# A change to a kernel

A Trainium2 kernel in raw Bass. Each change is traced through the code before it is run; then its result is given, and at the end why.

## The inputs

From the reference program:

~~~python
D_MODEL = 1024
BATCH = 1
SEQ = 256
DEPTH = 1
NSA_HEADS = 8
NSA_KV_GROUPS = 2
NSA_HPG = NSA_HEADS // NSA_KV_GROUPS
NSA_HEAD_DIM = 64
CMP_BLOCK = 32
CMP_STRIDE = 16
CMP_HIDDEN = 256
SLC_BLOCK = 64
SLC_COUNT = 16
WINDOW = 512
Q_BLOCK = 128
ROPE_THETA = 500000.0
ROPE_DIM = NSA_HEAD_DIM // 4
RET_HEADS = 4
RET_HEAD_DIM = 128
RET_CHUNK = 128
RET_ROT_BASE = 10000.0
MLP_HIDDEN = 4 * D_MODEL
NORM_EPS = 1e-6
NEG = -1e30
BIG = 1e30
NSA_Q_W = NSA_HEADS * NSA_HEAD_DIM
NSA_KV_W = NSA_KV_GROUPS * NSA_HEAD_DIM
RET_W = RET_HEADS * RET_HEAD_DIM
IN_SIZES = (NSA_Q_W, NSA_KV_W, NSA_KV_W, NSA_KV_W, NSA_KV_W, NSA_KV_W, NSA_KV_W, 3 * NSA_HEADS,
            RET_W, RET_W, RET_W, RET_W, D_MODEL, D_MODEL)
IN_WIDTH = sum(IN_SIZES)
MEM_LEN = 256
EPS = 1e-6
CHUNK = 64
SSD_D_INNER = D_MODEL
SSD_HEAD_DIM = 64
SSD_HEADS = SSD_D_INNER // SSD_HEAD_DIM
SSD_GROUPS = 2
SSD_STATE = 128
SSD_CONV = 4
SSD_CONV_CH = SSD_D_INNER + 2 * SSD_GROUPS * SSD_STATE
DT_MIN = 1e-3
def setup_inputs(seed=0):
    out = dict(first_inputs(seed))
    for name, value in second_inputs(seed + 1).items():
        if name != "x":
            out[name + "_2"] = value
    return out
def setup_inputs(seed=0):
    import zlib
    import numpy as np
    out = dict(_drawn_inputs(seed))
    spreads = {}
    factors = {'norm_mix': 2.808,
     'cmp_pos_k': 8.0,
     'cmp_pos_v': 2.811,
     'norm_mix_2': 2.838,
     'ssd_conv_b_2': 4.543,
     'ssd_norm_2': 5.445,
     'gla_b_a_2': 8.0,
     'gla_norm_2': 8.0,
     'norm_xattn_2': 8.0,
     'norm_mem_2': 8.0,
     'norm_ffn_2': 12.1,
     'norm_final_2': 8.011,
     'ssd_D_2': 8.0}
    for name, (base, spread) in spreads.items():
        noise = np.random.default_rng([zlib.crc32(name.encode()), seed]).standard_normal(out[name].shape)
        drawn = base * np.exp(spread * noise) if base else spread * noise
        out[name] = __import__('jax').numpy.asarray(drawn.astype(out[name].dtype))
    for name, factor in factors.items():
        out[name] = (out[name] * factor).astype(out[name].dtype)
    return out
~~~

## The kernel

This version passes the check below. Parts that the changes do not touch are left out, as marked.

~~~python
import math
from collections import deque, namedtuple
from contextlib import ExitStack
import numpy as np
import concourse.bass as bass
import concourse.mybir as mybir
F32 = mybir.dt.float32
F32R = mybir.dt.float32r
I32 = mybir.dt.int32
ALU = mybir.AluOpType
ACT = mybir.ActivationFunctionType
AX = mybir.AxisListType
P = 128
D = 1024
EPS = 1e-6
NEG = -1e30
RAW = 4
PARTS = 5
TILE = 1024
ROOM = 28100
NEVER = 1 << 30
# ... lines 22 to 26 left out
SEMS = (
    "x00", "x01", "x10", "x11", "gain", "ident", "consts", "decay", "cols", "rows", "pos", "w1k", "w1v", "w2k", "w2v", "wa2", "mem", "out",
    "pe", "hi", "lo",
    "act_step", "dve_step", "pool_step",
# ... lines 31 to 37 stand in the diff
    "px_max", "px", "mk_hi", "mk_lo", "mv_hi", "qx_hi", "pxT_hi", "ox_hi", "last_row", "before", "last_sum", "out_act", "out_rows",
)
Group = namedtuple("Group", "bank at use")
class Tile:
    def __init__(self, i, srcs, k, n, raw, h, l):
# ... lines 43 to 49 stand in the diff
    for name, n in sizes.items():
        out[name] = (at, n)
        at += n
    return out, at
# ... lines 54 to 57 left out
def chunks(v, n):
    return v.rearrange("p (c n) -> p c n", c=n)
class Room:
    def __init__(self, tensor, at):
        self.tensor, self.at = tensor, at
# ... lines 63 to 66 left out
def build(nc, a, out):
    with ExitStack() as ctx:
        def sbuf(name, shape, dt=F32):
            return ctx.enter_context(nc.sbuf_tensor(name, shape, dt))
        raws, parts = sbuf("raws", [P, RAW, TILE]), sbuf("parts", [P, PARTS, 2, TILE], F32R)
        consts, cols = sbuf("consts", [P, offsets(CONSTS)[1]]), sbuf("cols", [P, offsets(COLS)[1]])
        rows, posi = sbuf("rows", [P, offsets(ROWS)[1]]), sbuf("posi", [P, 2], I32)
        x, big = sbuf("x", [P, 2, D]), sbuf("big", [P, 2, D])
        w2k, w2v, wa2 = sbuf("w2k", [P, 2, 2, 64]), sbuf("w2v", [P, 2, 64]), sbuf("wa2", [80, 512])
        ident_, junk, half, ssq = sbuf("ident", [P, P]), sbuf("junk", [P, D]), sbuf("half", [P, 16]), sbuf("ssq", [P, 256])
# ... lines 77 to 81 left out
        room_r = sbuf("room_r", [P, ROOM], F32R)
        psum = ctx.enter_context(nc.psum_tensor("ps", [P, 8, 512], F32))
        s = {n: ctx.enter_context(nc.semaphore("s_" + n)) for n in SEMS}
        landed = [ctx.enter_context(nc.semaphore(f"s_landed{i}")) for i in range(RAW)]
        taken = [ctx.enter_context(nc.semaphore(f"s_taken{b}")) for b in range(8)]
# ... lines 87 to 92 left out
        upper, after = const("upper"), const("after")
        def f32(at, n):
            return room[:, at:at + n]
        def pair(at, c):
            return [room_r[:, at + i * 256 * c:at + (i + 1) * 256 * c].rearrange("p (c n) -> p c n", c=c)
# ... lines 98 to 108 left out
        sums = [[[stat(1) for _ in range(2)] for _ in range(2)] for _ in sq_of]
# ... lines 110 to 124 left out
        half_of = lambda g: slice(64 * g, 64 * g + 64)
# ... lines 126 to 139 left out
        k_parts = [room_r[:, at_sig1 + i:at_sig1 + i + 512].rearrange("p (b n) -> p b n", b=2) for i in (3072, 3584)]
# ... lines 141 to 158 left out
        w1v = f32(4096, 4096).rearrange("p (j n) -> p j n", j=16)
        rqT, rkT = (chunks(r1.take(1024), 4) for _ in range(2))
        RS = chunks(rqk_all[:, 0:1536], 4)
        decay = chunks(const("decay"), 4)
# ... lines 163 to 173 stand in the diff
        craw = chunks(r2.take(3108), 12)
        cv = chunks(r2.take(3072), 12)
        cw = col("conv_w").rearrange("p (c k) -> p c k", k=4)
# ... lines 177 to 183 left out
        cs, sel = room_r[:, 8448:8704], room_r[:, 8704:8720]
# ... lines 185 to 223 left out
        mv = [room_r[:, i:i + 2048].rearrange("p (t n) -> p t n", t=2) for i in (at_sig, 14336)]
        qx = chunks(room_r[:, at_sig + 2048:at_sig + 4096], 8)
        qx_rest = [chunks(room_r[:, i:i + 512], 2) for i in (at_a1, at_a1 + 512, at_sig + 4096, at_sig + 4608)]
        px = f32(12288, 2048).rearrange("p (t h n) -> p t h n", t=2, h=4)
        pxT = [room_r[:, i:i + 2048].rearrange("p (h m n) -> p h m n", h=4, m=2) for i in (0, 2048)]
        oxT = pair(4096, 8)
        xm, xden = stat(8), stat(8)
        mixT = [pair(8192, 8), pair(12288, 8)]
        gain_of = {u: gain2 if u == MIX2 else col(norm_gain[u]) for u in norm_gain}
# ... lines 233 to 239 stand in the diff
            count, uses, fifo, seen = 0, [0] * 8, deque(range(8)), {}
            def need(sem, n):
                if seen.get(id(sem), 0) < n:
                    seen[id(sem)] = n
                    e.wait_ge(sem, n)
# ... lines 245 to 261 left out
            def done(inst):
                nonlocal count
                count += 1
                inst.then_inc(s["pe"], 1)
                return count
            def ends(inst, name, b):
                where[name] = Group(b, done(inst), uses[b])
                fifo.append(b)
            def weight(src, k, n, paired=False):
                i, slot = len(tiles), len(loaded) % RAW
                raw = raws[:, slot, 0:k * n].rearrange("p (k n) -> p k n", k=k)
                h, l = (parts[:, i % PARTS, j, 0:k * n].rearrange("p (k n) -> p k n", k=k) for j in range(2))
                if paired:
                    srcs = [(raw[64 * g:64 * g + 64], src[64 * k * g:64 * k * (g + 1), :].rearrange("(k p) n -> p k n", p=64))
                            for g in range(2)]
                else:
                    srcs = [(raw, src.rearrange("(k p) n -> p k n", p=P))]
                t = Tile(i, srcs, k, n, raw, h, l)
                t.slot, t.before = slot, loaded[-RAW] if len(loaded) >= RAW else None
# ... lines 281 to 286 stand in the diff
                h, l = (parts[:, i % PARTS, j, 0:TILE].rearrange("p (k n) -> p k n", k=4) for j in range(2))
                t = Tile(i, [], 4, 256, chunks(w_sums[len(made) % 2], 4), h, l)
                t.sums, of.sums = of, t
                of.raw, of.h, of.l = (v.rearrange("p k (f n) -> p (k f) n", f=2)[:, 1:4, :] for v in (of.raw, of.h, of.l))
                tiles.append(t)
                made.append(t)
                t.nth_sums = len(made)
                return t
            def group(ps, pairs):
                for i, (l, r) in enumerate(pairs):
                    last = e.matmul(ps, l, r, start=i == 0, stop=i == len(pairs) - 1)
                return last
            def fm(name, w, c0, cn, hT, ready, first=0, paired=False):
                K = w.shape[0] // P
                for q0 in range(256 * first, cn, 256):
                    nb = min(256, cn - q0)
                    own = [weight(w[k0 * P:(k0 + 4) * P, c0 + q0:c0 + q0 + nb], 4, nb, paired) for k0 in range(0, K, 4)]
                    b = bank()
                    for c in range(0, nb, P):
                        ps = psum[:, b, 2 * c:2 * c + 256]
                        for k in range(K):
                            t = own[k // 4]
                            need(s["lo"], t.i + 1)
                            ready(k)
                            wh, wl = (v[:, k % 4, c:c + P] for v in (t.h, t.l))
                            e.matmul(ps, wh, hT[0][:, k, :], start=k == 0, stop=False)
                            e.matmul(ps, wh, hT[1][:, k, :], start=False, stop=False)
                            last = e.matmul(ps, wl, hT[0][:, k, :], start=False, stop=k == K - 1)
                            if c + P >= nb and k % 4 == 3 and k < K - 1:
                                t.release = done(last)
# ... lines 317 to 319 left out
                    own[-1].release = count
                    yield
            def tm(name, w, c0, cn, hT, ready, ahead=False, first=0, depths=None):
                K = w.shape[0] // P
                depths = depths or [2] * (K // 2)
                for b0 in range(512 * first, cn, 512):
                    nb = min(512, cn - b0)
                    own = [bank(), bank()]
                    tile_at = lambda k0, deep: weight(w[k0 * P:(k0 + deep) * P, c0 + b0:c0 + b0 + nb], deep, nb)
                    asked = None
                    k0 = 0
                    for deep, next_deep in zip(depths, depths[1:] + [0]):
                        w_ = asked or tile_at(k0, deep)
                        asked = None
                        need(s["lo"], w_.i + 1)
                        for t in range(2):
                            ps, tok = psum[:, own[t], 0:nb], slice(t * P, t * P + P)
                            for k in range(k0, k0 + deep):
                                ready(k, t)
                                wh, wl = w_.h[:, k - k0, :], w_.l[:, k - k0, :]
                                e.matmul(ps, hT[0][:, k, tok], wh, start=k == 0, stop=False)
                                e.matmul(ps, hT[0][:, k, tok], wl, start=False, stop=False)
                                last = e.matmul(ps, hT[1][:, k, tok], wh, start=False, stop=k == K - 1)
                            if not next_deep:
                                ends(last, (name, b0 // 512, t), own[t])
                        w_.release = done(last) if next_deep else count
                        k0 += deep
                        if ahead and next_deep:
                            asked = tile_at(k0, next_deep)
# ... lines 349 to 396 left out
            def lead(first, hT, ready):
                own = [bank() for _ in first]
                for k0 in (0, 4):
                    for (name, q, w, c0), b in zip(first, own):
                        w_ = weight(w[k0 * P:(k0 + 4) * P, c0 + 256 * q:c0 + 256 * q + 256], 4, 256)
                        need(s["lo"], w_.i + 1)
                        for c in (0, P):
                            ps = psum[:, b, 2 * c:2 * c + 256]
                            for k in range(k0, k0 + 4):
                                ready(k)
                                wh, wl = (v[:, k % 4, c:c + P] for v in (w_.h, w_.l))
                                e.matmul(ps, wh, hT[0][:, k, :], start=k + c == 0, stop=False)
                                e.matmul(ps, wh, hT[1][:, k, :], start=False, stop=False)
                                last = e.matmul(ps, wl, hT[0][:, k, :], start=False, stop=k == 7 and c == P)
                            if c and k0:
                                ends(last, (name, q), b)
                                w_.release = count
                            elif c:
                                w_.release = done(last)
# ... lines 416 to 514 left out
            def scores(p):
                t, i = divmod(p, 4)
                nk = P * (t + 1)
                need(s["qk"], 2)
# ... lines 519 to 553 left out
            def turn_r(name, src, t):
                need(s["r_rot"], 4 * t + 2 * (name == "rkT") + 2)
                turn((name, t), [src[:, t, h * P:h * P + P] for h in range(4)])
# ... lines 557 to 561 left out
            def ret_out(t):
                b = bank()
                out_of(*(("RS", h) for h in range(4)), ("rv", 0, 0), ("rv", 0, 1))
                for h in range(4):
                    pairs = [(RS[:, h, t * P:t * P + P], rv[:, 0, h * P:h * P + P])]
                    if t:
                        pairs.append((RS[:, h, 256:384], rv[:, 1, h * P:h * P + P]))
# ... lines 569 to 578 left out
            for p in range(8):
# ... lines 580 to 589 left out
                else:
                    where["pv", p] = Group(None, done(last), None)
# ... lines 592 to 606 left out
            run(fm(("first", 0), a["w_proj_a"][0], 0, D, nsaT, lambda k: out_of(("O", 0), ("O", 1)), paired=True),
                fm(("second", 0), a["w_proj_b"][0], 0, D, retT, lambda k: out_of(("retT", 0), ("retT", 1))))
            residual(MLP, "wo", tm("wo", a["w_out"][0], 0, D, mixT[0], mixed_ready(0)))
            def mlp(u, n, up, w_down):
                own = [bank() for _ in range(4)]
                sums_in = {}
                def product(ps, left, right, first=False, over=False):
                    for (lh, rh), begins, ends_ in (((0, 0), first, False), ((0, 1), False, False), ((1, 0), False, over)):
                        last = e.matmul(ps, left[lh], right[rh], start=begins, stop=ends_)
                    return last
                def down_by_sums(q):
                    first, over = q == by_sums[u][0], q == by_sums[u][-1]
                    if first:
                        sums_in.update({i: bank() for i in range(2)})
                    low, high = slice(0, 256), slice(256, 512)
                    c12, c11, c21 = psum[:, own[0], low], psum[:, own[0], high], psum[:, own[1], high]
                    p6, p5, p7, p1 = (psum[:, sums_in[i], c] for i in range(2) for c in (low, high))
                    w_ = weight(w_down[256 * q:256 * q + 256, 0:512], 2, 512)
                    sums = weight_sums(w_)
                    u11, u21, u12, u22 = ([v[:, k, t * P:t * P + P] for v in ups[q % 4]] for k in range(2) for t in range(2))
                    s3, s1, s2, s4 = ([v[:, i, :] for v in us[nth_sums[u][q] % 4]] for i in range(4))
                    w11, w22, w21 = ([v[:, i, :] for v in (w_.h, w_.l)] for i in range(3))
# ... lines 629 to 635 stand in the diff
                    product(p6, s2, t2, first)
                    last = product(p5, s1, t1, False, over)
                    if over:
                        ends(last, ("product", u, 0), sums_in[0])
# ... lines 640 to 657 stand in the diff
                            ends(last, (("down", u), h, t), own[2 * h + t])
# ... lines 659 to 670 stand in the diff
                                        own, n)
                down(n - 3, 1)
                if u == 0:
                    where["tail", MIX2] = Group(None, count, None)
# ... lines 675 to 679 left out
            def last_outputs(last_tiles, own, n):
                need(s["upT"], 16 + n)
                last_own = bank()
                for t, c, ps in ((0, slice(0, 512), psum[:, own[2], :]), (1, slice(0, 256), psum[:, own[3], 0:256]),
                                 (1, slice(256, 512), psum[:, last_own, 0:256])):
                    tok, alone = slice(t * P, t * P + P), c.start == 256
                    for q, w_ in last_tiles:
                        need(s["lo"], w_.i + 1)
                        for k in range(2):
                            wh, wl, (uh, ul) = w_.h[:, k, c], w_.l[:, k, c], ups[q % 4]
                            e.matmul(ps, uh[:, k, tok], wh, start=alone and q == n - 3 and k == 0, stop=False)
                            e.matmul(ps, uh[:, k, tok], wl, start=False, stop=False)
                            last = e.matmul(ps, ul[:, k, tok], wh, start=False, stop=q == n - 1 and k == 1)
# ... lines 693 to 696 left out
                for _, w_ in last_tiles:
                    w_.release = count
            wu = a["w_up"][0]
            after_residual(MLP, "wo", [("up", q, wu, 0) for q in range(2)])
            ups_of = fm("up", wu, 0, 4096, xT, x_ready(MLP), first=2)
# ... lines 702 to 704 left out
            mlp(0, 16, up_relu2, a["w_down"][0])
            w2 = a["w_in_2"][0]
            after_residual(MIX2, ("down", 0), [("cv", q, w2, 1024) for q in range(2)])
            convs = fm("cv", w2, 1024, 1536, xT, x_ready(MIX2), first=2)
# ... lines 709 to 711 left out
            fill = chain(tm("z", w2, 0, 1024, xT, x_ready(MIX2)), fm("gq", w2, 2576, 512, xT, x_ready(MIX2)),
                         fm("gk", w2, 3088, 512, xT, x_ready(MIX2)), tm("gv", w2, 3600, 1024, xT, x_ready(MIX2)),
                         tm("r", w2, 4624, 1024, xT, x_ready(MIX2)), fm("sig2", w2, 5664, 2048, xT, x_ready(MIX2)),
                         fm(("first", 1), a["w_up_ssd_2"][0], 0, D, yT, lambda k: need(s["yT"], 4)))
# ... lines 716 to 752 left out
            def diag(t, q):
# ... lines 754 to 763 left out
                if q % 2 == 0:
                    where["diag", t, q] = Group(None, done(last), None)
# ... lines 766 to 864 left out
            for h in range(4):
# ... lines 866 to 868 left out
                for t in range(2):
                    tok = slice(t * P, t * P + P)
# ... lines 871 to 908 left out
        def scalar(e):
# ... lines 910 to 916 left out
            def round_tile():
                nonlocal hi
                t = tiles[hi]
                if t.nth_sums:
                    e.wait_ge(s["w_sums"], t.nth_sums)
                else:
                    e.wait_ge(landed[t.slot], t.load)
                if gives_back(hi):
                    e.wait_ge(s["pe"], gives_back(hi))
                e.activation(t.h, t.raw, ACT.Copy).then_inc(s["hi"], 1)
# ... lines 927 to 953 left out
            def sum_of(v, t, q, u):
# ... lines 955 to 959 left out
                e.activation(junk[:, h:h + 512], v[:, t, 512 * q:512 * q + 512], ACT.Square, accum_out=sums[sq_of[u]][t][q],
                             scale=1 / 32).then_inc(s["sumsq"], 1)
            def rounds(u, q, eager=False, ts=(0, 1)):
                for t in ts:
# ... lines 964 to 967 left out
                    e.activation(dst_of[u][0][:, 4 * q:4 * q + 4, t * P:t * P + P],
                                 chunks(big[:, t, 512 * q:512 * q + 512], 4), ACT.Copy).then_inc(s["xT_hi"], 1)
            def mixed(u, sig):
                for q in range(4):
                    full((("second", u), q))
                    e.wait_ge(s["mix"], 4 * u + q + 1)
                    e.activation(mixT[u][0][:, 2 * q:2 * q + 2, :], sig[:, 8 + 2 * q:10 + 2 * q, :], ACT.Copy).then_inc(s["mix_hi"], 1)
# ... lines 975 to 1020 left out
            def qkv_out(blk):
                for t in range(2):
# ... lines 1023 to 1031 left out
                    copy_out(o, v, ("qkv", blk, t), scale=(MIX, t))
# ... lines 1033 to 1038 left out
            def tm_out(dst, name, blocks, u, f=ACT.Copy):
                for blk in range(blocks):
                    for t in range(2):
# ... lines 1042 to 1044 left out
                        e.activation(dst[:, t, 512 * blk:512 * blk + 512], psum[:, g.bank, :], f,
                                     scale=scaled(u, t)).then_inc(taken[g.bank], 1)
# ... lines 1047 to 1052 left out
            for i in range(2):
                full(("win", i))
                A, T = (halves(v) for v in (win_a[i], psum[:, where["win", i].bank, :]))
                step(e.activation(A[0:64, :, :], T[0:64, :, 0::2], ACT.Copy))
                step(e.activation(A[64:P, 0, :], T[64:P, 1, 1::2], ACT.Copy))
                emptied(e.activation(A[64:P, 1, :], T[64:P, 0, 1::2], ACT.Copy), ("win", i))
# ... lines 1059 to 1071 left out
            e.activation(q_parts[0], qT, ACT.Copy).then_inc(s["qk_hi"], 1)
            out_of("kT")
            e.activation(k_parts[0], kT, ACT.Copy).then_inc(s["qk_hi"], 1)
# ... lines 1075 to 1086 left out
            for g in range(2):
                r, c = half_of(g), slice(15 * g, 15 * g + 15)
                inst = e.activation(kTc[r, c], psum[r, where["kTc"].bank, c], ACT.Copy)
# ... lines 1090 to 1096 left out
            def scores(p):
# ... lines 1098 to 1104 left out
                for g in range(2):
                    S = halves(psum[:, where["S", p, g].bank, 0:2 * nk])
                    for br in range(2):
                        n = 2 * g + br
                        inst = e.activation(probs_of(p)[:, g, br, :], S[:, br, :], ACT.Exp, bias=nmax[:, p, n:n + 1],
                                            scale=0.125, accum_out=psums[:, p, n:n + 1])
# ... lines 1111 to 1121 left out
            emptied(e.activation(pcT[0:120, :], psum[0:120, where["cT"].bank, 0:256], ACT.Copy), "cT")
# ... lines 1123 to 1126 left out
            for p in range(8):
# ... lines 1128 to 1136 left out
                if p in (5, 7):
                    t = (p - 5) // 2
                    full(("retT", t))
                    e.activation(retT[0][:, :, t * P:t * P + P], chunks(psum[:, where["retT", t].bank, :], 4),
                                 ACT.Copy).then_inc(s["retT_hi"], 1)
                if p % 4 == 3:
                    t = p // 4
                    full(("O", t))
                    e.activation(nsaT[0][:, :, t * P:t * P + P], chunks(psum[:, where["O", t].bank, :], 4),
                                 ACT.Copy).then_inc(s["oT_hi"], 1)
# ... lines 1147 to 1154 left out
            def sums_rounded(u, q):
                if q in by_sums[u]:
                    n = nth_sums[u][q]
                    e.wait_ge(s["u_sums"], n + 1)
                    e.activation(us[n % 4][0], chunks(u_sums[n % 2], 4), ACT.Copy).then_inc(s["us_hi"], 1)
            def first_copied(u):
# ... lines 1161 to 1169 stand in the diff
                out_of(("up", q))
                e.activation(r, r, ACT.Square).then_inc(s["up"], 1)
                if q >= 4:
                    until(where["down", 0, q - 4].at)
# ... lines 1174 to 1181 stand in the diff
                for t in range(2):
                    e.wait_ge(s["z"], 2 * q + t + 1)
                    c = slice(512 * q, 512 * q + 512)
                    e.activation(z_squares[:, t, c], z[:, t, c], ACT.Square, accum_out=zsums[t][q], scale=1 / 32).then_inc(s["zsq"], 1)
# ... lines 1186 to 1189 left out
            def conv_in(q):
                full(("cv", q))
                out_of(("cv", q))
                for i in (2 * q, 2 * q + 1):
                    e.activation(cv[:, i, :], craw[:, i, 0:256], ACT.Identity, scale=cw[:, i, 0:1],
# ... lines 1195 to 1205 left out
            for t in range(2):
                e.wait_ge(s["zrstd"], t + 1)
                e.activation(x[:, t, :], z[:, t, :], ACT.Copy, scale=rstd[sq_of[MIX2]][t]).then_inc(s["y"], 1)
# ... lines 1209 to 1215 left out
            step(e.activation(a1T[0:16, :], psum[0:16, where["a1"].bank, 0:256], ACT.Copy))
            emptied(e.activation(a1T[64:80, :], psum[64:80, where["a1"].bank, 0:256], ACT.Copy), "a1")
# ... lines 1218 to 1230 left out
            step(e.activation(sums_, psum[:, where["dec"].bank, 0:32], ACT.Copy))
            e.wait_ge(s["pe"], where["cs"].at)
            e.activation(cs, psum[:, where["cs"].bank, 0:256], ACT.Copy).then_inc(s["cs_hi"], 1)
# ... lines 1234 to 1236 left out
            def seg(q):
# ... lines 1238 to 1240 left out
                for i in range(2):
                    full(("seg", q, i))
                    v = psum[:, where["seg", q, i].bank, :].rearrange("p (h t n) -> p h t n", h=2, t=2)
                    for t in range(2):
                        for h in range(2):
                            n = 4 * q + 2 * i + h
                            inst = e.activation(E(t, q)[:, 2 * i + h, :], v[:, h, t, :], ACT.Relu,
                                                bias=sums3[:, t, n:n + 1], scale=-1.0)
# ... lines 1249 to 1253 left out
                for t in range(2):
                    out_of(("seg", q, 1))
                    e.activation(E(t, q), E(t, q), ACT.Exp, scale=-1.0).then_inc(s["decays"], 1)
# ... lines 1257 to 1264 left out
            def y_out(t, g):
                full(("yT", t, g))
                e.wait_ge(s["yT_gain"], 2 * g + t + 1)
                e.activation(yT[0][:, 4 * g:4 * g + 4, t * P:t * P + P], chunks(xs[:, t, 512 * g:512 * g + 512], 4),
                             ACT.Copy).then_inc(s["yT_hi"], 1)
# ... lines 1270 to 1287 left out
            e.activation(tmpg, bcum, ACT.Exp, scale=1 / 16).then_inc(s["bexp"], 1)
            e.activation(kt_, bcum, ACT.Exp, scale=-1 / 16).then_inc(s["bexp"], 1)
            until(where["la", 1].at + 5)
            e.wait_ge(s["klast"], 1)
            e.activation(kh, kh, ACT.Exp, scale=1 / 16).then_inc(s["khexp"], 1)
            e.activation(dec.unsqueeze(2), bcum.rearrange("p h (c n) -> p (h c) n", c=4)[:, :, 63:64], ACT.Exp,
                         scale=1 / 16).then_inc(s["dec"], 1)
# ... lines 1295 to 1301 left out
            def o_T(j):
# ... lines 1303 to 1305 left out
                e.activation(oT[0][:, c0:c0 + 4, t * P:t * P + P], chunks(gr[:, t, 512 * (j % 2):512 * (j % 2) + 512], 4),
                             ACT.Copy).then_inc(s["oT2_hi"], 1)
# ... lines 1308 to 1323 left out
            def projections3():
                for q in range(4):
# ... lines 1326 to 1328 left out
                    e.activation(mkT[0][:, 2 * q:2 * q + 2, :], mk[:, 2 * q:2 * q + 2, :], ACT.Copy).then_inc(s["mk_hi"], 1)
                for blk in range(2):
                    for t in range(2):
# ... lines 1332 to 1334 left out
                        e.activation(mv[0][:, t, 512 * blk:512 * blk + 512], psum[:, g.bank, :], ACT.Copy,
                                     scale=scaled(MEM, t)).then_inc(s["mv_hi"], 1)
            put_behind(projections3())
            for q in range(4):
                full(("qx", q))
                e.activation(qx[:, 2 * q:2 * q + 2, :], halves(psum[:, where["qx", q].bank, :]), ACT.Copy).then_inc(s["qx_hi"], 1)
# ... lines 1341 to 1351 left out
            def px_T(h):
                full(("pxT", h))
                e.activation(pxT[0][:, h, :, :], halves(psum[:, where["pxT", h].bank, :]), ACT.Copy).then_inc(s["pxT_hi"], 1)
            px_T(0)
            px_T(1)
            for h in range(4):
# ... lines 1358 to 1360 left out
                e.activation(oxT[0][:, 2 * h:2 * h + 2, :], halves(psum[:, where["ox", h].bank, :]),
                             ACT.Copy).then_inc(s["ox_hi"], 1)
            residual("xo", FFN)
            until(where["spread", FFN].at)
            for q in range(11):
                until(where["gate", q].at)
                sums_rounded(1, q - 1)
# ... lines 1368 to 1374 left out
                e.activation(ups[q % 4][0], tmps[q % 4], ACT.Copy).then_inc(s["up_hi"], 1)
# ... lines 1376 to 1384 left out
            e.activation(junk[:, 512:768], x[:, 1, 512:768], ACT.Square, accum_out=sums[sq_of["final"]][1][1],
                         scale=1 / 32).then_inc(s["sumsq"], 1)
            e.wait_ge(s["rstd"], 2 * nth_rstd["final"] + 1)
            e.wait_ge(s["last_row"], 2)
            e.activation(x[:, 0, 0:512], big[:, 0, 0:512], ACT.Copy, scale=rstd[sq_of["final"]][0]).then_inc(s["out_act"], 1)
# ... lines 1390 to 1394 left out
            e.activation(x[:, 1, 0:512], big[:, 1, 0:512], ACT.Copy, scale=rstd[sq_of["final"]][1]).then_inc(s["out_act"], 1)
            e.wait_ge(s["out_act"], 2)
            e.dma_start(o[:, 1, 0:512], x[:, 1, 0:512]).then_inc(s["out"], 16)
            assert hi == len(tiles)
        block.scalar(scalar)
        def vector(e):
            lo, steps, behind, behind_at = 0, 0, iter(()), NEVER
# ... lines 1402 to 1407 left out
            def rest_of_tile():
                nonlocal lo
                t = tiles[lo]
                if t.sums and not t.nth_sums:
                    sums_of(t)
                e.wait_ge(s["hi"], lo + 1)
                e.tensor_tensor(t.l, t.raw, t.h.bitcast(F32), ALU.subtract).then_inc(s["lo"], 1)
                lo += 1
            def until(v):
                nonlocal behind_at
                while True:
                    tile_at = gives_back(lo) if lo < len(tiles) else NEVER
# ... lines 1420 to 1423 left out
                    else:
                        rest_of_tile()
# ... lines 1426 to 1445 left out
            def rest(src, dst, hi_sem, n, done_sem):
                e.wait_ge(s[hi_sem], n)
                tt(dst[1], src, dst[0].bitcast(F32), ALU.subtract).then_inc(s[done_sem], 1)
            def sums_of(t):
                raw, o = chunks(raws[:, t.slot, :], 4), t.sums.raw
                e.wait_ge(landed[t.slot], t.load)
                if t.sums.nth_sums > 2:
                    e.wait_ge(s["lo"], made[t.sums.nth_sums - 3].i + 1)
                step(e.tensor_tensor(o[:, 0:2, :], raw[:, 1:3, :], bc(raw[:, 0, :], 1, [P, 2, 256]), ALU.add))
                settle()
                step(e.tensor_tensor(o[:, 2, :], o[:, 0, :], raw[:, 2, :], ALU.add))
                settle()
                e.tensor_tensor(o[:, 3, :], o[:, 2, :], raw[:, 3, :], ALU.add).then_inc(s["w_sums"], 1)
            def sums_rest(u, q):
                if q in by_sums[u]:
                    n = nth_sums[u][q]
                    rest(chunks(u_sums[n % 2], 4), us[n % 4], "us_hi", n + 1, "usT")
            def join(u, factor):
                p6, p5, p7 = (psum[:, where["product", u, i].bank, c:c + 256] for i, c in ((0, 0), (0, 256), (1, 0)))
                first, w_, low, high = joined[:, 0, 256:512], joined[:, 0, 0:256], joined[:, 1, 0:256], joined[:, 1, 256:512]
                until(where["product", u, 1].at)
                e.wait_ge(s["first_product"], u + 1)
                step(tt(joint, p6, first, ALU.subtract))
                settle()
                emptied(tt(w_, joint, p5, ALU.subtract), ("product", u, 0))
                step(tt(high, p7, joint, ALU.subtract))
                out_of(("product", u, 0))
                emptied(tt(low, w_, p7, ALU.subtract), ("product", u, 1))
                stt(x[:, 0, 0:512], joined[:, 0, :], factor[0], x[:, 0, 0:512], ALU.mult, ALU.add).then_inc(s["joined"], 1)
                settle()
                out_of(("product", u, 1))
                stt(x[:, 1, 0:512], joined[:, 1, :], factor[1], x[:, 1, 0:512], ALU.mult, ALU.add).then_inc(s["joined"], 1)
                e.wait_ge(s["joined"], 2 * u + 2)
# ... lines 1479 to 1487 left out
                    e.wait_ge(s["pe"], where[name].at)
                    emptied(tt(block_of(t, q), chunks(bank_of(name), 4), bc(gain_of[u][:, 4 * q:4 * q + 4], 2, [P, 4, P]),
                               ALU.mult), name)
# ... lines 1491 to 1496 stand in the diff
                    c = slice(512 * q, 512 * q + 512)
                    e.wait_ge(s["pe"], where[name, q, t].at)
                    if factor is None:
# ... lines 1500 to 1503 left out
                    emptied(inst, (name, q, t))
                for t in range(2):
                    if not late:
# ... lines 1507 to 1525 stand in the diff
                    e.wait_ge(s["rows"], 80)
                    for q in range(2):
                        for t in range(2):
                            c = slice(512 * q, 512 * q + 512)
# ... lines 1530 to 1543 left out
            def gated(u, sig):
                for q in range(4):
                    name = ("first", u), q
# ... lines 1547 to 1551 left out
            def mixed(u, sig):
                until(where[("first", u), 3].at + 1)
# ... lines 1554 to 1565 left out
            rest_of_tile()
            rests(MIX, 0, (1,))
            rest_of_tile()
            rest_of_tile()
            gains(MIX, 1, True)
            rest_of_tile()
# ... lines 1572 to 1636 left out
            def rotations():
                yield where["hid", 1].at
                rotate_r("rq", rq, 0)
                rest(qT, q_parts, "qk_hi", 1, "qk")
                rest(kT, k_parts, "qk_hi", 2, "qk")
# ... lines 1642 to 1651 left out
            for i, pe_col in enumerate(("pe_k", "pe_v")):
                until(where["win", i].at)
                out_of(("win", i))
                A = win_a[i]
                src = bass.AP(A.tensor, A.offset, [list(A.ap[0]), [1, 16], [128, 2], [8, 15]])
                tt(win_b[i][:, 0:480].rearrange("p (j g c) -> p j g c", j=16, g=2), src,
# ... lines 1658 to 1760 left out
                    emptied(tt(l_, chunks(bank_of(("O", t)), 4), h_.bitcast(F32), ALU.subtract), ("O", t))
            mixed(0, sig1)
            residual("wo", MLP)
# ... lines 1764 to 1773 stand in the diff
            residual(("down", 0), MIX2, mlp_rstd, "mlp_rstd")
            spread(MIX2)
            into_craw = fm_out(craw[:, :, 3:259], "cv", 6)
# ... lines 1777 to 1837 left out
            for t in range(2):
# ... lines 1839 to 1842 left out
                if t == 0:
                    rows_ = slice(32, 48)
# ... lines 1845 to 1867 left out
            def y_part(t, g):
                c = slice(512 * g, 512 * g + 512)
# ... lines 1870 to 1997 left out
            def projections3():
# ... lines 1999 to 2005 left out
                for blk in range(2):
                    for t in range(2):
                        g, c = where["mv", blk, t], slice(512 * blk, 512 * blk + 512)
# ... lines 2009 to 2048 left out
            for q in range(11):
                r, name = tmps[q % 4], ("gate", q)
                until(where[name].at)
                sums_rest(1, q - 1)
# ... lines 2053 to 2061 left out
            def add(q, t):
                full((name, q, t))
                c = slice(512 * q, 512 * q + 512)
# ... lines 2065 to 2073 left out
            part, rest_ = x[:, 1, 512:768], x[:, 1, 768:D]
            e.wait_ge(s["rstd"], 2 * nth_rstd["final"] + 1)
            out_of((name, 1, 0))
            stt(x[:, 0, 512:D], x[:, 0, 512:D], rstd[sq_of["final"]][0], gain[:, 512:D], ALU.mult, ALU.mult).then_inc(s["out_rows"], 1)
# ... lines 2078 to 2082 left out
            e.wait_ge(s["before"], 1)
            e.tensor_tensor_reduce(junk[:, 768:D], rest_, rest_, 1 / D, last_sums[2], ALU.mult, ALU.add, sum_D).then_inc(s["last_sum"], 1)
# ... lines 2085 to 2087 left out
            stt(rest_, rest_, rstd[sq_of["final"]][1], gain[:, 768:D], ALU.mult, ALU.mult).then_inc(s["out_rows"], 1)
            assert lo == len(tiles)
        block.vector(vector)
        def gpsimd(e):
# ... lines 2092 to 2101 left out
            def normed(after_, order):
                for t in range(2):
                    s0, s1 = sums[sq_of[after_]][t]
# ... lines 2105 to 2112 left out
            def up_sums_of(u, q):
                n = nth_sums[u][q]
                v, o = tmps[q % 4].rearrange("p k (t n) -> p (k t) n", t=2), chunks(u_sums[n % 2], 4)
                if n >= 2:
                    e.wait_ge(s["usT"], n - 1)
                step(e.tensor_tensor(o[:, 0:2, :], v[:, 0:4:3, :], bc(v[:, 1, :], 1, [P, 2, P]), ALU.subtract))
                settle()
# ... lines 2120 to 2127 stand in the diff
                        e.wait_ge(s["up"], q + 1)
                    up_sums_of(u, q)
            def rsqrt_mean(o, ss, n, sem):
                step(e.tensor_scalar(o, ss, 1.0 / n, EPS, ALU.mult, ALU.add))
# ... lines 2132 to 2144 left out
            for i in range(2):
                c = slice(256 * i, 256 * i + 256)
# ... lines 2147 to 2155 left out
                e.dma_start(row(name), v.partition_broadcast(P)).then_inc(s["rows"], 16)
            normed(MLP, (3, 4))
            for t in range(2):
                r = rstd[sq_of[MLP]][t]
# ... lines 2160 to 2165 stand in the diff
                            a["w_in_2"][0][:, c0:c0 + 16].rearrange("(k p) n -> p k n", p=P)).then_inc(s["narrow"], 16)
            e.memset(craw[:, :, 0:3], 0.0).then_inc(s["pad"], 1)
            for t in range(2):
                s0, s1 = sums[sq_of[MIX2]][t]
# ... lines 2170 to 2214 left out
            of, n = sums[sq_of["final"]], 4 * sq_of["final"]
# ... lines 2216 to 2226 left out
            e.tensor_tensor(before_D, of[1][1], before_1, ALU.add).then_inc(s["before"], 1)
# ... lines 2228 to 2230 left out
        def sync(e):
            xin = a["x"].rearrange("b (t p) d -> p (b t) d", p=P)
            e.dma_start(ident, a["ident"]).then_inc(s["ident"], 16)
            e.dma_start(x[:, 1, 0:512], xin[:, 1, 0:512]).then_inc(s["x10"], 16)
# ... lines 2235 to 2241 stand in the diff
                    e.dma_start(to, v).then_inc(landed[t.slot], 16)
                if t.i == 2:
                    for half_ in range(2):
# ... lines 2245 to 2251 left out
            for t, n in ((0, 1), (1, 3)):
                e.wait_ge(s["out_rows"], n)
                e.dma_start(o[:, t, 512:D], x[:, t, 512:D]).then_inc(s["out"], 16)
            e.wait_ge(s["out"], 64)
        block.sync(sync)
def shape_constants():
# ... lines 2258 to 2263 left out
    tok = i[:, None] + P * np.arange(2)[None, :]
    v["cmask"] = np.where(end[None, None, :] <= tok[:, :, None], 0.0, NEG).reshape(P, 30)
    v["crow"] = tok >= 31
# ... lines 2267 to 2284 left out
WEIGHTS = ["x", "w_in", "cmp_k_w1", "cmp_k_w2", "cmp_v_w1", "cmp_v_w2", "w_proj_a", "w_proj_b", "w_out", "w_up",
           "w_down", "norm_final", "mem_2", "w_in_2", "ssd_dt_bias_2", "ssd_A_log_2", "ssd_D_2", "gla_w_a2_2",
           "w_up_ssd_2", "w_up_gla_2", "w_o_2", "w_xq_2", "w_xkv_2", "w_xo_2", "w_ffn_in_2", "w_ffn_out_2",
           "norm_final_2"]
def kernel(**inputs):
# ... lines 2290 to 2309 left out
    out = nc.dram_tensor("out_0", (1, 256, D), F32, kind="ExternalOutput").ap()
# ... lines 2311 to 2313 left out
~~~

## The check

Each version is built for the chip and then run in the instruction-level simulator with its race detector on. The run must end, and the outputs must be finite and agree with the reference within bounds. A version can fail by a data race, a semaphore race, a deadlock, NaN or inf, wrong values, a read of memory that it has not written, or a refusal by the build. The simulator fills memory that was never written with NaN and refuses most reads of bytes that still belong to an earlier tile.

## Change 1, to the kernel above

~~~diff
--- before.py
+++ after.py
@@ -31,7 +31,8 @@
     "final_col", "gain2", "sumsq", "zsq", "rstd", "z", "zrstd", "mlp_rstd", "x_scale", "spread", "xT_hi", "xT", "y",
     "zeros", "red", "trig", "q_rot", "r_rot", "gsig", "again", "no_keys", "win_end", "windows", "pc_sub", "pc_exp", "pc", "nmax", "weighed",
     "ret_sq", "ret_rstd", "ret", "oT_hi", "retT_hi", "gates", "mix", "mix_hi", "mixT", "up", "up_hi", "upT",
-    "qk_hi", "qk", "w_sums", "u_sums", "us_hi", "usT", "first_product", "joined",
+    "qk_hi", "qk", "w_sums", "u_sums", "us_hi", "usT", "first_product", "joined", "sent_hi", "sent_minus",
+    "sent_lo0", "sent_lo1", "sent_lo2",
     "pad", "conv_in", "conv", "silu", "gated", "Aexp", "dt", "soft_e", "soft_exp", "soft_sq", "soft", "a", "a_twice", "narrow", "sel", "cs_hi", "decays", "X", "Xd", "E",
     "y_sq", "y_sum", "y_rstd", "y_out", "yT_gain", "yT_hi", "yT", "la", "la_min", "la_ln", "bcum", "bexp", "qt", "kt",
     "klast", "khexp", "kh", "dec", "e2", "r", "o_sum", "o_rstd", "o_out", "oT2_hi", "oT2",
@@ -43,7 +44,7 @@
         self.i, self.srcs, self.k, self.n = i, srcs, k, n
         self.raw, self.h, self.l = raw, h, l
         self.slot = self.load = self.before = None
-        self.sums = self.nth_sums = None
+        self.sums = self.nth_sums = self.nth_sent = None
         self.release = None
 def offsets(sizes):
     at, out = 0, {}
@@ -163,11 +164,12 @@
         rss, rrs = stat(8), stat(8)
         ups = [pair(4096 + 1024 * i, 2) for i in range(4)]
         tmps = [chunks(f32(8192 + 512 * i, 512), 2) for i in range(4)]
-        by_sums = [range(1, 14), range(1, 10)]
+        by_sums = [range(15), range(1, 10)]
         nth_sums = [{q: i for i, q in enumerate(by_sums[0])}, {q: i + len(by_sums[0]) for i, q in enumerate(by_sums[1])}]
         w_sums = [f32(14592 + 1024 * i, 1024) for i in range(2)]
         u_sums = [f32(16640 + 512 * i, 512) for i in range(2)]
         us = [[chunks(v[:, :, :].rearrange("p c n -> p (c n)"), 4) for v in pair(17664 + 1024 * i, 2)] for i in range(4)]
+        at_sent = (10240, 12288, 24576)
         joint = f32(21760, 256)
         joined = f32(22272, 1024).rearrange("p (t n) -> p t n", t=2)
         r2 = Room(room, 8192)
@@ -233,7 +235,7 @@
         dst_of = {MIX: xT, MLP: xT, MIX2: xT, MEM: memT, XATTN: xT, FFN: xT}
         BLOCKS = [(t, q) for q in range(2) for t in range(2)]
         where = {}
-        tiles, loaded, made = [], [], []
+        tiles, loaded, made, sent = [], [], [], []
         def gives_back(i):
             return tiles[i - PARTS].release if i >= PARTS else 0
         def tensor(e):
@@ -281,6 +283,17 @@
                 t.load = 16 * len(srcs) + (t.before.load if t.before else 0)
                 tiles.append(t)
                 loaded.append(t)
+                return t
+            def weight_sent(src):
+                slot, at = len(loaded) % RAW, at_sent[len(sent) % 3]
+                raw = chunks(raws[:, slot, :], 2)
+                h, l = (chunks(room_r[:, i:i + 1024], 2) for i in (at, at + 1024))
+                t = Tile(None, [(raw, src.rearrange("(k p) n -> p k n", p=P))], 2, 512, raw, h, l)
+                t.slot, t.before = slot, loaded[-RAW]
+                t.load = 16 + t.before.load
+                sent.append(t)
+                loaded.append(t)
+                t.nth_sent = len(sent)
                 return t
             def weight_sums(of):
                 i = len(tiles)
@@ -629,7 +642,7 @@
                     t1, t3, t2, t4 = ([v[:, i, :] for v in (sums.h, sums.l)] for i in range(4))
                     need(s["lo"], w_.i + 1)
                     product(p1, u11, w11, first)
-                    product(c11, u12, w21)
+                    product(c11, u12, w21, first and q == 0)
                     need(s["usT"], nth_sums[u][q] + 1)
                     w_.release = done(product(c12, s4, w22))
                     need(s["lo"], sums.i + 1)
@@ -640,18 +653,26 @@
                     last = product(p7, s3, t3, False, over)
                     if over:
                         ends(last, ("product", u, 1), sums_in[1])
-                    sums.release = done(product(c21, u22, t4))
+                    sums.release = done(product(c21, u22, t4, first and q == 0))
                 def down(q, h):
                     need(s["upT"], (16 if u else 0) + q + 1)
                     if h == 0 and q in by_sums[u]:
                         return down_by_sums(q)
-                    w_ = weight(w_down[256 * q:256 * q + 256, 512 * h:512 * h + 512], 2, 512)
-                    need(s["lo"], w_.i + 1)
+                    if h and q in asked:
+                        w_ = asked[q]
+                        need(s[f"sent_lo{(w_.nth_sent - 1) % 3}"], 16 * ((w_.nth_sent - 1) // 3 + 1))
+                    else:
+                        w_ = weight(w_down[256 * q:256 * q + 256, 512 * h:512 * h + 512], 2, 512)
+                        need(s["lo"], w_.i + 1)
                     for t in range(2):
                         ps, tok = psum[:, own[2 * h + t], :], slice(t * P, t * P + P)
                         for k in range(2):
                             wh, wl, (uh, ul) = w_.h[:, k, :], w_.l[:, k, :], ups[q % 4]
-                            e.matmul(ps, uh[:, k, tok], wh, start=q == 0 and k == 0, stop=False)
+                            if h == 0 and t and k == 0 and q == by_sums[u][-1] + 1 and 0 in by_sums[u]:
+                                for c in (slice(0, 256), slice(256, 512)):
+                                    e.matmul(ps[:, c], uh[:, k, tok], wh[:, c], start=False, stop=False)
+                            else:
+                                e.matmul(ps, uh[:, k, tok], wh, start=q == 0 and k == 0, stop=False)
                             e.matmul(ps, uh[:, k, tok], wl, start=False, stop=False)
                             last = e.matmul(ps, ul[:, k, tok], wh, start=False, stop=q == n - 1 and k == 1)
                         if q == n - 1:
@@ -659,12 +680,20 @@
                     w_.release = count if q == n - 1 else done(last)
                     if h:
                         where["down", u, q] = Group(None, count, None)
+                asked = {}
+                def ask(q):
+                    if u == 0:
+                        asked[q] = weight_sent(w_down[256 * q:256 * q + 256, 512:D])
                 for q in range(2, n):
+                    if q > 2:
+                        ask(q - 2)
                     up(q)
                     down(q - 2, 0)
                     if q < n - 1:
                         down(q - 2, 1)
+                ask(n - 2)
                 down(n - 2, 0)
+                ask(n - 1)
                 down(n - 1, 0)
                 if u:
                     return last_outputs([(q, weight(w_down[256 * q:256 * q + 256, 512:D], 2, 512)) for q in range(n - 3, n)],
@@ -1161,9 +1190,20 @@
                 full(("product", u, 1))
                 e.activation(joined[:, 0, 256:512], psum[:, where["product", u, 1].bank, 256:512],
                              ACT.Copy).then_inc(s["first_product"], 1)
+            def sent_rounded(n):
+                t = sent[n]
+                e.wait_ge(landed[t.slot], t.load)
+                if n >= 3:
+                    e.wait_ge(s["pe"], sent[n - 3].release)
+                e.activation(t.h, t.raw, ACT.Copy).then_inc(s["sent_hi"], 1)
+                e.wait_ge(s["sent_hi"], n + 1)
+                e.activation(t.l, t.h.bitcast(F32), ACT.Copy, scale=-1.0).then_inc(s["sent_minus"], 1)
             def up(q):
                 until(where["up", q].at)
-                sums_rounded(0, q - 1)
+                if q > 2:
+                    sums_rounded(0, q - 1)
+                if q > 1:
+                    sent_rounded(q - 2)
                 full(("up", q))
                 r = tmps[q % 4]
                 emptied(e.activation(r, halves(psum[:, where["up", q].bank, :]), ACT.Relu), ("up", q))
@@ -1174,8 +1214,11 @@
                     e.wait_ge(s["pe"], where["down", 0, q - 4].at)
                 e.wait_ge(s["up"], q + 1)
                 e.activation(ups[q % 4][0], r, ACT.Copy).then_inc(s["up_hi"], 1)
+                if q in (1, 2):
+                    sums_rounded(0, q - 1)
             for q in range(16):
                 up(q)
+            sent_rounded(14)
             first_copied(0)
             residual(("down", 0), MIX2)
             for q in range(2):
@@ -1491,6 +1534,9 @@
             def rests(u, q, ts=(0, 1)):
                 for t in ts:
                     rest(block_of(t, q), place(dst_of[u], 4 * q, t), "xT_hi", 4 * u + 2 * q + t + 1, "xT")
+            def due_rest(u):
+                if gives_back(lo) < where["tail", u].at:
+                    rest_of_tile()
             def residual(name, u, factor=None, factor_in=None, n=0):
                 late = u == MIX2
                 def add(q, t):
@@ -1507,19 +1553,19 @@
                         until(where[name, 0, t].at)
                     add(0, t)
                 if late:
-                    rest_of_tile()
+                    due_rest(u)
                 gains(u, 0, late)
                 if late:
-                    rest_of_tile()
+                    due_rest(u)
                 rests(u, 0)
                 if late:
-                    rest_of_tile()
+                    due_rest(u)
                 for t in range(2):
                     if not late:
                         until(where["tail", u].at if u != "final" else where[name, 1, t].at)
                     add(1, t)
                 if late:
-                    rest_of_tile()
+                    due_rest(u)
                 gains(u, 1, True)
                 rests(u, 1)
                 if u == MIX2:
@@ -1764,10 +1810,13 @@
             for q in range(16):
                 r, name = tmps[q % 4], ("up", q)
                 until(where[name].at)
-                sums_rest(0, q - 1)
+                if q > 2:
+                    sums_rest(0, q - 1)
                 full(name)
                 e.wait_ge(s["up"], q + 1)
                 rest(r, ups[q % 4], "up_hi", q + 1, "upT")
+                if q in (1, 2):
+                    sums_rest(0, q - 1)
             e.wait_ge(s["gain2"], 1)
             e.wait_ge(s["mlp_rstd"], 2)
             join(0, [mlp_rstd[:, t:t + 1] for t in range(2)])
@@ -2120,8 +2169,14 @@
                 step(e.tensor_tensor(o[:, 2, :], o[:, 1, :], v[:, 0, :], ALU.add))
                 settle()
                 e.tensor_tensor(o[:, 3, :], v[:, 2, :], o[:, 2, :], ALU.subtract).then_inc(s["u_sums"], 1)
+            def send(n):
+                t = sent[n]
+                e.wait_ge(s["sent_minus"], n + 1)
+                e.dma_start(t.l, t.srcs[0][1].bitcast(F32R), accum_op=ALU.add).then_inc(s[f"sent_lo{n % 3}"], 16)
             def all_up_sums(u):
                 for q in by_sums[u]:
+                    if u == 0 and q > 1:
+                        send(q - 2)
                     if u:
                         e.wait_ge(taken[where["prod", q].bank], where["prod", q].use)
                     else:
@@ -2160,6 +2215,8 @@
                 e.wait_ge(s["rstd"], 2 * nth_rstd[MLP] + t + 1)
                 e.tensor_tensor(mlp_rstd[:, t:t + 1], r, r, ALU.mult).then_inc(s["mlp_rstd"], 1)
             all_up_sums(0)
+            for n in (13, 14):
+                send(n)
             e.wait_ge(s["xT"], 4 * MIX2 + 4)
             for i, c0 in enumerate((5648, 2560)):
                 e.dma_start(narrow[:, :, 16 * i:16 * i + 16],
@@ -2235,7 +2292,10 @@
             w1_behind = {7: 0, 9: 1, 11: 2, 12: 3, 17: 4, 18: 5, 19: 6, 21: 7}
             for t in loaded:
                 if t.before:
-                    e.wait_ge(s["lo"], t.before.i + 1)
+                    if t.before.nth_sent:
+                        e.wait_ge(s["sent_hi"], t.before.nth_sent)
+                    else:
+                        e.wait_ge(s["lo"], t.before.i + 1)
                     if t.before.sums:
                         e.wait_ge(s["w_sums"], t.before.sums.nth_sums)
                 for to, v in t.srcs:
~~~

### Trace

1. The hunks in order.
- `SEMS` gains `sent_hi`, `sent_minus`, `sent_lo0..2`. `Tile` gains `nth_sent`.
- `by_sums[0]` goes from 1..13 to 0..14. `at_sent` names three 2048-word areas in the room.
- `weight_sent` makes tiles with a raw slot, no index in `tiles`, and h and l in the room.
- `down_by_sums` gets start flags on `c11` and `c21` at q=0.
- `down` takes h=1 tiles from `asked` and splits one matmul. The loop calls `ask`.
- ScalarE gets `sent_rounded`, and `sums_rounded` moves for q 1 and 2. VectorE gets `due_rest`, and `sums_rest` moves for q 1 and 2.
- GpSimd gets `send`, an accumulating DMA. Sync waits on `sent_hi` when the slot's former tile was a sent one.

2. PSUM starts at q=0. No plain h=0 matmul with start now precedes the sums. `product(c11, ..., first and q == 0)` writes `own[0]` high with start. The Trainium skill (PSUM page) says this clears the bits of the whole 2 KiB bank. `c12` is `own[0]` low and comes after `c11`, so it overwrites, then accumulates. `c21` is `own[1]` high and starts that bank as the last product of q=0. No product writes `own[1]` low. The bank therefore stays clean for q=1..14, where the flag is False.

3. Is `own[1]` low valid at the end? The first write to it is q=15, t=1, k=0. The condition `q == by_sums[u][-1] + 1 and 0 in by_sums[u]` gives q=15 for u=0. The split writes 0:256 (bits clear, overwrite) and 256:512 (bits set, add), both with start False. The later `wl` matmul covers 512 columns, all with bits set. The remaining share of that quarter comes from `join`, which adds `joined[:, 1, :]` into x. For u=1 the range starts at 1, so q=0 stays plain with `start=q == 0 and k == 0`. Both layers hold.

4. Counts of sent tiles. The loop has q=3..15 asking 1..13, then `ask(14)` and `ask(15)`: 15 tiles, sent[n] for weight row q=n+1. `down(0,1)` finds nothing asked and uses a plain tile. ScalarE rounds n=0..13 in `up(2..15)`, then `sent_rounded(14)`. GpSimd sends n=0..12 at q=2..14, then 13 and 14. The PE wait is `16 * ((nth_sent - 1) // 3 + 1)` on semaphore `(nth_sent-1)%3`, matching `n % 3`. All agree.

5. Raw slots. Trip 2 loads up a, up b, d(0,0), d(0,1); each later trip loads sent, up a, up b, d. That is four per trip with RAW=4. sent[0] follows the first up tile of trip 2 in its slot, and sync waits on `lo` for it. sent[1] follows sent[0], and sync waits `sent_hi` >= 1. The only reader of a sent raw is the first Copy, which increments `sent_hi`, because l is made from `t.h` and the DMA reads DRAM. `landed` totals follow `16 + t.before.load`. Each load waits for a reader of the previous one, so two loads never share a count.

6. Can sync, ScalarE and PE deadlock in a middle trip? `until(where["up", q].at)` may round tiles of up(q+1), whose loads come after sent[q-2]. That load waits for `sent_hi` >= q-2, the rounding of sent[q-3]. ScalarE did it in `up(q-1)`. With q=6 this is sent[3], done in up(5). Next, `sent_rounded(q-2)` needs a load already allowed. Its `pe` wait is for sent[q-5], row q-4, read in trip q-2, before up(q). No cycle.

7. GpSimd against ScalarE. At q=5 GpSimd waits `sent_minus` >= 4, produced inside ScalarE `up(5)`. Before that ScalarE waits for `u_sums` of row 4, which GpSimd issued after send(2). Then GpSimd waits `up` >= 6, later in the same `up(5)`. PE `down(4,1)`, trip 6, needs send(3), so it follows. No cycle.

8. First sums. ScalarE rounds row 0 at the end of `up(1)` and row 1 at the end of `up(2)`; VectorE does the same with `sums_rest`. GpSimd needs `usT` >= 1 at q=2 and >= 2 at q=3. Both are produced without needing u_sums 2 or 3. Rows 2..14 go at the start of up(3..15). No row is missed or done twice, and `n + 1` counts in order, so FFN starts at 15 and remains consistent.

9. The l buffer. ScalarE writes h, waits `sent_hi`, writes -h, and increments `sent_minus`. GpSimd waits for that before the add. The skill's DMA page warns that nothing holds an accumulate's bytes against another access. Here the next writer of that l is n+3, after `sent[n].release`, which the PE gives only after the full 16 of `sent_lo`. Three semaphores keep in-flight DMAs apart, so an early count from another DMA cannot satisfy the wait.

10. Is the DMA legal? Accumulate and cast are SWDGE only by that page, and GpSimd issues it. Source and destination are both 128 x 2 x 512 words. The page treats a float32r destination as a cast; whether cast and accumulate combine in one DMA, the Trainium skill does not say. Numerically w-h is what the VectorE subtraction gave.

11. Room overlap. The areas are 10240..12288, 12288..14336 and 24576..26624. Tmps end at 10240, `w_sums` start at 14592, `joined` ends at 23296 and ROOM is 28100. `mixT[0]` l at 10240 was last read by `wo`, before up(2) on the PE. `craw`/`cv` from 8192 are written after MIX2 groups, which need every xT block and so every `down`. The MIX tenants of 24576 are in left-out lines. ScalarE's first write there follows up(3)'s PE wait, which is late.

12. Us and tmps reuse. Row q+4's relu follows `u_sums` of row q, awaited by `sums_rounded`. `us[n % 4]` is rewritten at the start of up(q+1), when the PE has passed `down(q-4)`.

13. PSUM banks. `sums_in` are now taken after up(2); they are the unused bank and that of up(0), emptied by ScalarE's up(0). Two remain for up(3) and up(4), whose former users are up(1) and up(2). No wait reaches forward.

14. End of the MLP. Tiles run up15a, up15b, d13, s13, d14, s14, d15, cv0a, cv1a, cv0b, cv1b, z's first tile. The wait for cv1b is s14's release, before `down(15,0)`. For z's first tile it is d15's release, below the `tail` count after `down(13,1)`. The next one is cv0a's release, above `tail`. Four unconditional rests would wait for a release that itself needs VectorE's later `add(1, t)`. `due_rest` stops there. ScalarE's matching residual lines are left out; the printed lines show no fixed count.

15. cv0b's raw slot follows sent[14], so sync needs `sent_hi` 15. `sent_rounded(14)` precedes `first_copied` and depends on row 12's `down` and on its own load. It closes.

16. Weighing. No fault was found in starts, counts, slots or orders. The riskiest access is the accumulating DMA into `t.l`; `e.wait_ge(s["sent_minus"], n + 1)` before it and the PE's `need` on `sent_lo` close it. What remains open is the unseen tenant of 24576, the unseen ScalarE residual, and the builder's view of a float32r accumulate. The forecast is a pass.

Verdict before the run: it passes the check (chance of passing: 77 in 100).

### Result

The version passed the check. It also gave the right result on a Trainium2 chip.

## Why change 1 passed

A near version failed with a semaphore race:

~~~text
SemaphoreRace: Pool (I-11427) increments semaphore 174:s_sent_lo from 16 to 32 and is not ordered after PE (I-1856)'s wait for it >= 16, which can be met by Pool (I-11418) (incremented it to 16) and also by this update: on hardware the wait may pass after either.
~~~

From that version to this one:

~~~diff
--- before.py
+++ after.py
@@ -32,5 +32,6 @@
     "zeros", "red", "trig", "q_rot", "r_rot", "gsig", "again", "no_keys", "win_end", "windows", "pc_sub", "pc_exp", "pc", "nmax", "weighed",
     "ret_sq", "ret_rstd", "ret", "oT_hi", "retT_hi", "gates", "mix", "mix_hi", "mixT", "up", "up_hi", "upT",
-    "qk_hi", "qk", "w_sums", "u_sums", "us_hi", "usT", "first_product", "joined", "sent_hi", "sent_minus", "sent_lo",
+    "qk_hi", "qk", "w_sums", "u_sums", "us_hi", "usT", "first_product", "joined", "sent_hi", "sent_minus",
+    "sent_lo0", "sent_lo1", "sent_lo2",
     "pad", "conv_in", "conv", "silu", "gated", "Aexp", "dt", "soft_e", "soft_exp", "soft_sq", "soft", "a", "a_twice", "narrow", "sel", "cs_hi", "decays", "X", "Xd", "E",
     "y_sq", "y_sum", "y_rstd", "y_out", "yT_gain", "yT_hi", "yT", "la", "la_min", "la_ln", "bcum", "bexp", "qt", "kt",
@@ -660,5 +661,5 @@
                     if h and q in asked:
                         w_ = asked[q]
-                        need(s["sent_lo"], 16 * w_.nth_sent)
+                        need(s[f"sent_lo{(w_.nth_sent - 1) % 3}"], 16 * ((w_.nth_sent - 1) // 3 + 1))
                     else:
                         w_ = weight(w_down[256 * q:256 * q + 256, 512 * h:512 * h + 512], 2, 512)
@@ -2172,5 +2173,5 @@
                 t = sent[n]
                 e.wait_ge(s["sent_minus"], n + 1)
-                e.dma_start(t.l, t.srcs[0][1].bitcast(F32R), accum_op=ALU.add).then_inc(s["sent_lo"], 16)
+                e.dma_start(t.l, t.srcs[0][1].bitcast(F32R), accum_op=ALU.add).then_inc(s[f"sent_lo{n % 3}"], 16)
             def all_up_sums(u):
                 for q in by_sums[u]:
~~~

The tightest place is the completion count of the accumulating DMAs. `send(n)` waits only for `sent_minus` and never for the PE's use of the earlier tile. `sent_rounded` waits for `sent[n - 3].release` only from n = 3. So `send(0)` and `send(1)` can both be in flight.

In the near version both raised `s["sent_lo"]`. The message names Pool's increment from 16 to 32 as unordered after the PE's wait for >= 16. The wait for 16 is the first tile's. By the Trainium skill (DMA page), two DMAs in flight on one semaphore can fill each other's count, so the PE could read a `t.l` that still holds partly -h.

Here `sent_lo{n % 3}` gives n, n+1 and n+2 separate semaphores. Tiles n and n+3 share one, but `e.wait_ge(s["pe"], sent[n - 3].release)` precedes the Copies that feed `sent_minus`. That release follows the PE's `need(s[f"sent_lo{...}"], ...)`. The next increment is therefore ordered after the wait, and the rewriting of the same l area after its last read. Targets 16 to 80 match five DMAs on each semaphore.

The deciding rule is in the message and on that page; the order is in the code.

The trace in hindsight. The forecast was right. Step 9 decided it: it named the three semaphores and the release that orders n+3. Step 4's counts stand: 15 sent tiles, five per semaphore. One statement in step 11 is false: "`craw`/`cv` from 8192 are written after MIX2 groups". GpSimd's `memset(craw[:, :, 0:3], 0.0)` instead follows `e.wait_ge(s["xT"], 4 * MIX2 + 4)`, which still puts it after the MLP's reads. Steps 11, 13 and 14 leaned on left-out lines: the tenants of 24576, the `bank` helper and ScalarE's `residual`. The pass shows no fault there, and the run on the chip gave the right result with step 10's float32r accumulate.

To carry over. When tiles are filled by DMAs that can be in flight together and are waited for separately, check that each has its own completion semaphore, and that a semaphore's next increment is ordered after the wait on its previous value, here through the slot's release, or after the increments that this wait counted.
